# A change to a kernel

A Trainium2 kernel in raw Bass. Each change is traced through the code before it is run; then its result is given, and at the end why.

## The inputs

From the reference program:

~~~python
D_MODEL = 1024
BATCH = 1
SEQ = 256
DEPTH = 1
GRID_W = 64
CTX_LEN = 256
N_BRANCH = 3
D_BR = D_MODEL // 2
HY_ORDER = 2
HY_BANDS = 16
HY_POS_DIM = 1 + 2 * HY_BANDS
HY_FILTER_HID = 64
HY_DECAY_SLOW = 3.07
HY_DECAY_FAST = 15.35
FN_GROUPS = 4
FN_GROUP_W = D_BR // FN_GROUPS
ML_HEADS = 4
ML_HD = D_BR // ML_HEADS
ML_CHUNK = 128
ML_FGATE_LO = 3.0
ML_FGATE_HI = 6.0
P_HY = 3 * D_BR
P_FN = D_BR
P_ML = 4 * D_BR
P_MLG = 4 * ML_HEADS
P_GATE = N_BRANCH * D_MODEL
OFF_FN = P_HY
OFF_ML = OFF_FN + P_FN
OFF_MLG = OFF_ML + P_ML
OFF_GATE = OFF_MLG + P_MLG
P_TOT = OFF_GATE + P_GATE
MOE_GROUPS = 4
MOE_PER_GROUP = 4
MOE_EXPERTS = MOE_GROUPS * MOE_PER_GROUP
MOE_TOPK = 2
EXPERT_HID = D_MODEL // 4
EPS = 1e-6
DEPTH_2 = 2
HEAD_DIM = 64
D_MIX = D_MODEL
A_HEADS = (3 * D_MIX) // (8 * HEAD_DIM)
A_WIDTH = A_HEADS * HEAD_DIM
IDX_HEADS = 4
IDX_DIM = HEAD_DIM
DSA_TOPK_MAX = 256
B_HEADS = D_MIX // (4 * HEAD_DIM)
B_QK_DIM = HEAD_DIM // 2
B_WIDTH = B_HEADS * HEAD_DIM
def setup_inputs(seed=0):
    out = dict(first_inputs(seed))
    for name, value in second_inputs(seed + 1).items():
        if name != "x":
            out[name + "_2"] = value
    return out
def setup_inputs(seed=0):
    import zlib
    import numpy as np
    out = dict(_drawn_inputs(seed))
    spreads = {}
    factors = {'norm1_w': 3.059,
     'norm2_w': 5.322,
     'hy_f_freq': 3.845,
     'ml_conv_b': 8.0,
     'ml_norm_w': 5.69,
     'moe_rg_b': 8.0,
     'moe_re_b': 8.0,
     'diff_lambda_2': 3.7,
     'diff_subln_2': 8.0,
     'g_attn_2': 6.464,
     'g_ffn_2': 5.451,
     'g_final_2': 5.578}
    for name, (base, spread) in spreads.items():
        noise = np.random.default_rng([zlib.crc32(name.encode()), seed]).standard_normal(out[name].shape)
        drawn = base * np.exp(spread * noise) if base else spread * noise
        out[name] = __import__('jax').numpy.asarray(drawn.astype(out[name].dtype))
    for name, factor in factors.items():
        out[name] = (out[name] * factor).astype(out[name].dtype)
    return out
~~~

## The kernel

This version passes the check below. Parts that the changes do not touch are left out, as marked.

~~~python
import math
from contextlib import ExitStack
import concourse.bass as bass
import numpy as np
from concourse import mybir
F32 = mybir.dt.float32
I32 = mybir.dt.int32
ALU = mybir.AluOpType
ACT = mybir.ActivationFunctionType
AX = mybir.AxisListType
P = 128
T = 256
NT = T // P
D = 1024
KD = D // P
DBR = D // 2
# ... lines 17 to 27 left out
A_H, B_H, C_H, HD = 6, 4, 6, 64
# ... lines 29 to 37 left out
NS = 3
SLOT = 6144
CONST = {}
# ... lines 41 to 47 left out
NCONST = NTABLE
NEARLY, NFILTER = CONST["cs"][0], CONST["ict"][0]
COLS = [("c", "c", 0, 8), ("c_ctx", "c_ctx", 0, 8), ("c_2", "c_2", 0, 8), ("n1", "norm1_w", 0, 8), ("n2", "norm2_w", 0, 8),
        ("ga0", "g_attn_2", 0, 8), ("ga1", "g_attn_2", 8, 8), ("gf0", "g_ffn_2", 0, 8), ("gf1", "g_ffn_2", 8, 8),
        ("hcb", "hy_conv_b", 0, 12), ("mcb", "ml_conv_b", 0, 8), ("skip", "hy_skip", 0, 8),
        ("ab0", "ada_b", 0, 48), ("ab1", "b_ada_2", 0, 48), ("ab2", "b_ada_2", 48, 48),
        ("bz", "b_in", 0, 24), ("bg", "b_in", GATE0, 24),
        ("hcw", "hy_conv_w", 0, 108), ("mcw", "ml_conv_w", 0, 72)]
# ... lines 56 to 64 left out
def packed_columns(inputs):
    out = np.zeros((P, NCOL), np.float32)
    for name, src, at, n in COLS:
        flat = np.asarray(inputs[src], np.float32).reshape(-1)
        start = at if at >= GATE0 else at * P
        out[:, COL[name]:COL[name] + n] = flat[start:start + n * P].reshape(n, P).T
    gates = np.asarray(inputs["b_in"], np.float32)[0, MLG0:GATE0].reshape(2, 2, NH)
# ... lines 72 to 75 left out
def packed_filter(inputs):
    out = np.zeros((64, NFILT), np.float32)
    out[0:33, 0:64] = np.asarray(inputs["hy_f_w1"])[0]
    out[:, 64:128] = np.asarray(inputs["hy_f_w2"])[0]
    for i, name in enumerate(("hy_f_b1", "hy_f_b2", "hy_f_freq")):
        out[:, 128 + i] = np.asarray(inputs[name])[0]
    t = np.arange(T, dtype=np.float32) / np.float32(T)
    bands = np.linspace(1e-4, 15, 16, dtype=np.float32)
    ang = np.float32(2 * math.pi) * t[:, None] * bands[None, :]
    out[0:33, 131:131 + T] = np.concatenate([t[:, None], np.cos(ang), np.sin(ang)], -1).T
    return out
def packed_gate_columns(inputs):
    out = np.zeros((P, KD, 32), np.float32)
    w = np.asarray(inputs["w_in"], np.float32)[0, :, MLG0:GATE0]
    out[:, :, 0:16] = w.reshape(KD, P, 16).transpose(1, 0, 2)
    return out.reshape(P, KD * 32)
def packed_experts(inputs):
    def blocks(name):
        return np.asarray(inputs[name], np.float32)[0]
    def gate_up(gate, up, lo, hi):
        both = np.stack([gate[..., lo:hi], up[..., lo:hi]], -2)
        return np.ascontiguousarray(both.reshape(both.shape[0], KD, P, 2 * (hi - lo)))
    def down(w):
        return np.ascontiguousarray(w.reshape(w.shape[0], -1, 2, P, D).swapaxes(2, 3)).reshape(w.shape[0], -1, P, 2 * D)
    def grouped(w):
        return w.reshape(G1, 4, D, E1H).swapaxes(1, 2).reshape(G1, D, 4 * E1H)
    g2, u2 = blocks("w_exp_gate_2"), blocks("w_exp_up_2")
    return {"gate_up_1": gate_up(grouped(blocks("moe_w_gate")), grouped(blocks("moe_w_up")), 0, 4 * E1H),
            "down_1": down(blocks("moe_w_down").reshape(G1, 4 * E1H, D)),
# ... lines 105 to 110 stand in the diff
        o, w = CONST[name]
        blob[: a.shape[0], o:o + w] = a.reshape(a.shape[0], w)
    def rows(a):
        return a.reshape(NT, P, -1).transpose(1, 0, 2)
    put("ident", np.eye(P))
    put("ones", np.ones((P, P)))
    put("strips", (np.arange(P)[:, None] % 32 == np.arange(20)).astype(np.float32))
    t = np.arange(T, dtype=np.float32) / np.float32(T)
# ... lines 119 to 132 left out
    sel = np.zeros((P, 2, NH))
# ... lines 134 to 136 left out
    gsel = np.zeros((P, 2, 64))
# ... lines 138 to 142 left out
    put("tneg", -t.reshape(NT, P).T)
    inv = [1.0 / (500000.0 ** (np.arange(0, r, 2, dtype=np.float32) / r)) for r in (16, 8)]
    put("eps", np.full((P, 1), EPS))
    put("quarter", (np.arange(P)[:, None] // 32 == np.arange(4)).astype(np.float32))
    put("inv", np.tile(np.concatenate(inv).astype(np.float32), (P, 1)))
    return blob
G1 = E1 // 4
NA = 12
PASSES = ("q", "k", "kc", "v", "vc", "o", "vh", "x1", "x2", "fn")
IN1_UNIT = {"q": 0, "k": 1, "kc": 1, "v": 2, "vc": 2, "o": 3, "vh": 4, "x1": 5, "x2": 6, "fn": 7}
ROWS = ("v", "vc", "o")
ADA_UNITS = [("ada0", u) for u in range(NA)] + [("ada1", u) for u in range(NA)]
# ... lines 155 to 157 left out
NROW = 2 * NA - 4
SUMMED_AT = 128
C_AT = {"c_ctx": 0, "c": 6, "c_2": 26}
MERGE_ORDER = (2, 1, 0)
QUAD = 4608
def unit_order():
    loads, releases = ADA_UNITS[0:4], ADA_UNITS[0:4]
    for p, name in enumerate(PASSES):
        a, b = ADA_UNITS[4 + 2 * p:6 + 2 * p]
        unit = ("in1", IN1_UNIT[name])
        loads = loads + ([unit] if unit not in loads else []) + [a, b]
        held = [unit] if name not in ("k", "v") else []
        early = 5 + 2 * p not in SUMMED and 5 + 2 * p < LAST_STRIP
        releases = releases + [a] + ([b] + held if early else held + [b])
# ... lines 172 to 177 stand in the diff
ADA_GROUP = {3: 0, 7: 1, NCH - 1: 2}
def half_done(sem, p, half):
    name = PASSES[p]
# ... lines 181 to 183 left out
NCELL, CELL = 9, NS * SLOT // 9
CAP, NB = 96, 3
MOE_WIDTHS = {"moe1": (4 * E1H,), "moe2": (1024, 1024, 768)}
MOE_JOBS = {"moe1": G1, "moe2": E2}
def moe_steps(name):
    return [(j, c, w) for j in range(MOE_JOBS[name]) for c, w in enumerate(MOE_WIDTHS[name])]
def unit_plan():
    plan, n, wide = {}, 0, 0
    used, full, cfull = [0] * NCELL, [0] * NS, [0] * NCELL
    order = {unit: i + 1 for i, unit in enumerate(RELEASES)}
    at, quads = [0] * (NS * SLOT // 512), [0] * 4
    for name, j in LOADS:
        if name in ("merge", "out1"):
            s = wide % NS
            wide, full[s] = wide + 1, full[s] + 1
            span, count = range(12 * s, 12 * s + 12), full[s]
        else:
            s = min(range(4), key=lambda i: at[9 * i])
            quads[s] += 1
            span, count = range(9 * s, 9 * s + 9), quads[s]
        plan.setdefault(name, {})[j] = (s, max(at[i] for i in span), count)
        for i in span:
            at[i] = order[name, j]
    plan = {name: (tuple(units[j] for j in sorted(units)),) for name, units in plan.items()}
    n = len(RELEASES)
    used = [max(at[4 * c:4 * c + 4]) for c in range(NCELL)]
# ... lines 210 to 216 left out
    for name, count, body in STAGES:
        if body:
            steps = moe_steps(name)
            first, at, gu, dn = 3 * (wide % NS), 0, [], []
            for s in range(len(steps) + 1):
                if name == "moe2" and s and (s - 1) % 3 == 0:
                    first, at = (first + KD) % NCELL if s == 1 else first, 0
                if s < len(steps):
                    gu.append([narrow((first + at + k) % NCELL) for k in range(KD)])
                    at += KD
# ... lines 227 to 257 left out
IN1_COLS = (ML0, ML0 + DBR, ML0 + 2 * DBR, ML0 + 3 * DBR, 0, DBR, 2 * DBR, 3 * DBR)
# ... lines 259 to 261 left out
R_EXP, R_SQ, R_H3, R_DEC, R_FT, R_LAM = 6144, 6144, 10240, 3072, 14336, 15104
# ... lines 263 to 266 left out
R_MG, R_MA, R_MT, R_YA, R_HE, R_SE, R_ST, R_YE, R_IOTA, R_MW, R_YB, R_ROW = 0, 2048, 4096, 6144, 8192, 9728, 9920, 10944, 11968, 12096, 12288, 14400
# ... lines 268 to 271 left out
TURN_BANK = {"index": 4, "B": 4, "A0": 2, "A1": 7, "A2": 2, "C0": 2, "C1": 2, "C2": 2}
# ... lines 273 to 285 left out
def build(nc, A, blob_in, out):
    with ExitStack() as ctx:
        def sb(name, shape, dt=F32):
            return ctx.enter_context(nc.sbuf_tensor(name, shape, dt))
        sems = {}
        def sem(name):
            if name not in sems:
                sems[name] = ctx.enter_context(nc.semaphore(name))
            return sems[name]
        ring = sb("ring", [P, NS, SLOT])
        blob = sb("blob", [P, NCONST])
# ... lines 297 to 300 left out
        late = sb("late", [P, 2 * D])
# ... lines 302 to 337 left out
        ps = ctx.enter_context(nc.psum_tensor("ps", [P, 8, 512], F32))
        def const(name, n=P):
            o, w = CONST[name]
            return blob[0:n, o:o + w]
        def const2(name):
            return const(name).rearrange("p (b n) -> p b n", b=NT)
        def region(off, *shape):
            n = int(np.prod(shape))
            v = arena[:, off:off + n]
            if len(shape) == 1:
                return v
            names = "abcd"[:len(shape)]
            return v.rearrange(f"p ({' '.join(names)}) -> p {' '.join(names)}", **dict(zip(names, shape)))
# ... lines 351 to 361 left out
        gi, gf, gm, gB = (late[0:64, 512 * i:512 * (i + 1)] for i in range(4))
# ... lines 363 to 369 left out
        macc = late[:, :].rearrange("p (k n) -> p k n", k=KD)
        sgm = rowv[:, :].rearrange("p (i m n) -> p i m n", i=2, m=2)
        h3 = region(R_H3, NT, 2, 2, DBR)
        srow = region(R_SQ, 2 * DBR)
        xn2 = xn[:, :].rearrange("p (b n) -> p b n", b=NT)
        hTc = late[:, :].rearrange("p (k n) -> p k n", k=KD)
        all_ps = ps[:, :, :].rearrange("p b n -> p (b n)")
        full = [sem(f"slot{s}_full") for s in range(NS)]
        quad_full = [sem(f"quad{s}_full") for s in range(4)]
        quads = ring[:, :, :].rearrange("p s n -> p (s n)").rearrange("p (s n) -> p s n", s=4)
        cell_full = [sem(f"cell{c}_full") for c in range(NCELL)]
        cells = ring[:, :, :].rearrange("p s n -> p (s n)").rearrange("p (c n) -> p c n", c=NCELL)
# ... lines 382 to 388 left out
        one_head = [rowv[:, :].rearrange("p (h n) -> p h n", h=4), late[:, 0:D].rearrange("p (h n) -> p h n", h=4)]
# ... lines 390 to 399 left out
        fetch = [blob[0:CAP, CONST[name][0]:CONST[name][0] + D] for name in ("cs", "ict")]
        block = ctx.enter_context(nc.Block())
        @block.sync
        def _(sp):
            def enter(entry):
                s, free, _ = entry
# ... lines 406 to 415 stand in the diff
                                 w.rearrange("(k p) n -> p k n", p=P)).then_inc(full[s], 16)
                sp.dma_start(ring[:, s, 4096:SLOT].rearrange("p (k n) -> p k n", k=2),
                             wd.rearrange("(k p) n -> p k n", p=P)).then_inc(full[s], 16)
            def straight(name, j):
                if (name, j) in SUMS_BEFORE:
# ... lines 421 to 434 stand in the diff
                    o, w = IN2_COLS[j]
                    columns(s, A["w_in_2"][int(name[-1]), :, o:o + w], w)
                elif name.startswith("out2"):
                    columns(s, A["w_out_2"][int(name[-1]), :, h], 512)
                elif name == "ff":
                    chunk(s, A["w_ff_gate_2"][0, :, c], A["w_ff_up_2"][0, :, c], A["w_ff_down_2"][0, c, :])
                else:
                    gate_and_branch(s, j)
            def gate_and_branch(s, j):
                k, half = MERGE_ORDER[j // 2], j % 2
                src = A["w_in"][0, :, GATE0 + (2 * k + half) * 512:GATE0 + (2 * k + half + 1) * 512]
                dst = ring[:, s, 0:4096].rearrange("p (k n) -> p k n", k=KD)
                for a in (0, 4):
                    sp.dma_start(dst[:, a:a + 4, :],
                                 src[a * P:(a + 4) * P, :].rearrange("(k p) n -> p k n", p=P)).then_inc(full[s], 16)
                sp.dma_start(ring[:, s, 4096:SLOT].rearrange("p (k n) -> p k n", k=NBR),
                             A["w_branch"][0, k, :, half * 512:(half + 1) * 512].rearrange("(k p) n -> p k n", p=P)
                             ).then_inc(full[s], 16)
            for name, j in LOADS:
                straight(name, j)
            done = {}
            def gate_up_cell(name, step, k):
                job, c, width = moe_steps(name)[step]
                cell, free, _, _ = PLAN[name][0][step][k]
                sp.wait_ge(used, free)
                src = {"moe1": "gate_up_1", "moe2": ("gate_up_2", "gate_up_2", "gate_up_last")[c]}[name]
                src = A[src][job, c, k] if src == "gate_up_2" else A[src][job, k]
                sp.dma_start(cells[:, cell, 0:2 * width], src).then_inc(cell_full[cell], 16)
            def down_cell(name, step, m):
                job, c, width = moe_steps(name)[step]
                cell, free, _, _ = PLAN[name][1][step][m]
                sp.wait_ge(used, free)
                src = A["down_1"][job, m] if name == "moe1" else A["down_2"][job, 4 * c + m]
                sp.dma_start(cells[:, cell, :], src).then_inc(cell_full[cell], 16)
# ... lines 469 to 483 left out
            for b in range(NT):
                sp.wait_ge(sem("y_final"), b + 1)
                sp.dma_start(out[0, b * P:(b + 1) * P, :], xn2[:, b, :]).then_inc(sem("stored"), 16)
            sp.wait_ge(sem("stored"), 16 * NT)
        @block.gpsimd
        def _(pool):
            pool.dma_start(region(R_DEC, 2048), A["hy_decay"][0].rearrange("o d c -> (o d c)").partition_broadcast(P)
                           ).then_inc(sem("decay_in"), 16)
            pool.wait_ge(sem("half_mm"), 2)
            pool.dma_start(blob[:, NFILTER:NCONST], blob_in[:, NFILTER:NCONST]).then_inc(sem("rows_in"), 16)
            pool.dma_start(wmlg[:, :, :].rearrange("p k n -> p (k n)"), A["gate_columns"][:, :]).then_inc(sem("rows_in"), 16)
            pool.dma_start(rowv[:, :], A["b_in"][0, ML0 + 2 * DBR:MLG0].partition_broadcast(P)).then_inc(sem("rows_in"), 16)
            pool.dma_start(mlnw[:, :], A["ml_norm_w"][0].partition_broadcast(P)).then_inc(sem("rows_in"), 16)
            pool.dma_start(rb1[:, 0:4], A["moe_rg_b"][0].partition_broadcast(P)).then_inc(sem("rows_in"), 16)
            pool.dma_start(rb1[:, 4:20], A["moe_re_b"][0].partition_broadcast(P)).then_inc(sem("rows_in"), 16)
            pool.dma_start(rw[:, :, 0:4], A["moe_rg_w"][0].rearrange("(k p) n -> p k n", p=P)).then_inc(sem("rows_in"), 16)
            pool.dma_start(rw[:, :, 4:20], A["moe_re_w"][0].rearrange("(k p) n -> p k n", p=P)).then_inc(sem("rows_in"), 16)
            pool.dma_start(subln[:, :, :].rearrange("p a b -> p (a b)"),
                           A["diff_subln_2"].rearrange("a b -> (a b)").partition_broadcast(P)).then_inc(sem("rows_in"), 16)
            pool.dma_start(posi[:, :], A["positions_2"][0].rearrange("(b p) -> p b", p=P), allow_slow_non_contiguous=True).then_inc(sem("rows_in"), 16)
            pool.wait_ge(sem("hy_u"), 3)
            pool.dma_start(lamr[:, :, :, :].rearrange("p a b c -> p (a b c)"),
                           A["diff_lambda_2"].rearrange("a b c -> (a b c)").partition_broadcast(P)).then_inc(sem("rows_in"), 16)
            for name in ("moe1", "moe2"):
                for r0 in range(0, MOE_JOBS[name] * CAP, T):
                    r1 = min(r0 + T, MOE_JOBS[name] * CAP)
                    pool.dma_start(sorted_of[name][r0:r1, :], A["x"][0, 0:r1 - r0, :]).then_inc(sem(f"{name}_sorted"), 16)
            pool.wait_ge(sem("turned"), 6)
            pool.dma_start(late[:, 0:D], A["norm_f_w"].partition_broadcast(P)).then_inc(sem("late_in"), 16)
            pool.dma_start(late[:, D:2 * D], A["g_final_2"].partition_broadcast(P)).then_inc(sem("late_in"), 16)
            pool.wait_ge(sem("router_mm"), 1)
            pool.dma_start(rw[:, :, 0:E2], A["w_router_2"][0].rearrange("(k p) n -> p k n", p=P)).then_inc(sem("rows_in"), 16)
            for i, name in enumerate(("moe1", "moe2")):
                pool.wait_ge(sem("flag"), i + 1)
                over = pool.value_load(flags[P - 1:P, i:i + 1], min_val=0, max_val=1)
                with pool.If(over > 0):
                    pool.drain()
                with pool.Else():
# ... lines 522 to 535 left out
                    for t_ in range(picked[name]):
                        for b in range(NT):
                            dst = region((R_YA, R_YB)[t_], NT, D)[:, b, :]
# ... lines 539 to 541 left out
                pool.drain()
        @block.tensor
        def _(pe):
            mm = nc.tensor.matmul
            def busy(n, bank, at=0):
                for _ in range(n):
                    mm(ps[:, bank, at:at + T], const("ones"), blob[:, 0:T], start=True, stop=True)
# ... lines 549 to 552 left out
            def unit(entry):
                s, _, n = entry
                pe.wait_ge(full[s], DMA3 * n)
# ... lines 556 to 571 left out
            def gate_rows(a):
                pe.wait_ge(sem("diag"), a + 1)
                for g in range(16):
                    last = mm(ps[:, 4 + g // 4, (g % 4) * P:(g % 4 + 1) * P], const("ones"), xn[:, g * P:(g + 1) * P],
                              start=True, stop=True)
                last.then_inc(sem("gaterow_mm"), 1)
            def strip_rows(i):
# ... lines 579 to 584 left out
                pe.wait_ge(quad_full[s], DMA3 * n)
                at, rows = (0, 32) if i < 4 else (C_AT["c" if name == "ada0" else "c_2"] - (i - 4), NROW)
                for r in range(2):
                    for g in range(4):
                        k = 2 * g + r
                        last = mm(ps[32 * g:32 * g + rows, 2, :], cstrip[:, k, at:at + rows], quads[:, s, k * 512:(k + 1) * 512],
                                  start=r == 0 and i <= 4, stop=r == 1 and (i < 4 or i == LAST_STRIP))
                last.then_inc(sem("strip_mm") if i < 4 or i == LAST_STRIP else used, 1)
            def strip_columns(i):
                name, u = ADA_UNITS[i]
                s = PLAN[name][0][u][0]
                if i in SUMMED:
                    pe.wait_ge(sem("ada_sum"), SUMMED.index(i) + 1)
                    pe.wait_ge(sem("mod_in"), 1)
                    w, o, n = const("ones")[:, 0:1], SUMMED_AT + 4 * (i - 4), 1
                elif i < 4:
                    pe.wait_ge(sem("strip_in"), i + 1)
                    w, o, n = const("strips")[:, 0:C_AT["c"] + 1:C_AT["c"]], 8 * i, 2
                elif i == LAST_STRIP:
                    pe.wait_ge(sem("strip_in"), 5)
                    w, o, n = const("strips")[:, 0:NROW], 32, NROW
                else:
                    return
                for m in range(4):
                    if i == LAST_STRIP:
                        dst = ps[:, 3, o + m:o + m + 4 * NROW - 3:4]
                    else:
                        dst = ps[:, 3, o + n * m:o + n * m + n]
                    last = mm_strips(dst, quads[:, s, 4096 + m * P:4096 + (m + 1) * P], w, start=True, stop=True)
                last.then_inc(used, 1)
# ... lines 615 to 620 left out
            mm(ps[0:64, 0, 0:T], fw1, feats, start=True, stop=True).then_inc(sem("filter_mm"), 1)
            pe.wait_ge(sem("ident_in"), 16)
            pe.wait_ge(sem("c_act"), 1)
            strip_rows(0)
# ... lines 625 to 633 stand in the diff
            filter_rows(0, 1, 4)
            strip_rows(2)
            filter_rows(1, 0, 6)
            strip_columns(2)
# ... lines 638 to 645 stand in the diff
                    busy(fill[b], spare)
                    pe.wait_ge(sem("normed"), NT * i + b + 1)
                    for k in range(KD):
                        last = nc.tensor.transpose(ps[:, bank + k // 2, (k % 2) * T + b * P:(k % 2) * T + (b + 1) * P],
# ... lines 650 to 652 left out
            def hT_part(name, k):
                if k % 2 == 0:
                    pe.wait_ge(sem("hT_low" if k < KD // 2 else "hT_high"), 2 * TRS.index(name) + 1 + (k % 4) // 2)
            def rows_by(s, src, bank, n=512, name=None):
                for b in range(NT):
                    for k in range(KD):
                        if b == 0 and name:
                            hT_part(name, k)
# ... lines 661 to 668 stand in the diff
                for half in range(2):
                    if name in ROWS:
                        n_dve += 1
# ... lines 672 to 675 left out
            def bank_free(p, half):
# ... lines 677 to 679 left out
                else:
                    pe.wait_ge(sem("filter_h3"), 4)
            def source(p):
# ... lines 683 to 688 left out
            def piece(p, i):
                s, _, n = entries[IN1_UNIT[PASSES[p]]]
                if i == 0:
                    pe.wait_ge(quad_full[s], DMA3 * n)
                src, half = source(p), i // 2
                if i % 2 == 0:
                    bank_free(p, half)
                if PASSES[p] in ROWS:
                    for k in range(4 * (i % 2), 4 * (i % 2) + 4):
# ... lines 698 to 704 stand in the diff
                    last.then_inc(sem("half_mm"), 1)
                elif i == 3:
                    done_sem(p, last)
            def norm_of_filters():
                pe.wait_ge(sem("hT_low"), 4)
                pe.wait_ge(sem("hT_high"), 4)
                pe.wait_ge(sem("filter_sq"), 1)
                for o in range(2):
                    for g, (b, ri) in enumerate((b, ri) for b in range(NT) for ri in range(2)):
                        last = mm(ps[32 * g:32 * g + 32, 6 + o, :], const("ones")[:, 0:32], sq(b, o, ri), start=True, stop=True)
                last.then_inc(sem("filter_rows_mm"), 1)
            def norm_columns_of_filters():
                pe.wait_ge(sem("filter_rows_in"), 1)
                for c in range(2 * NBR):
                    last = mm_strips(ps[:, 6, c:c + 1], srow[:, c * P:(c + 1) * P], const("strips")[:, 0:1], start=True, stop=True)
                last.then_inc(sem("filter_ssum"), 1)
            def spectrum(i):
# ... lines 722 to 724 left out
                else:
                    pe.wait_ge(sem("kn_in"), 1)
                    pe.wait_ge(sem("spectra_tables_in"), 16)
# ... lines 728 to 732 left out
            def gate_rows_in():
                pe.wait_ge(sem("rows_in"), 16 * N_ROWS_IN)
                for i, src in enumerate((hTc, hT)):
# ... lines 736 to 741 left out
            def gates_apart():
                pe.wait_ge(sem("ml_ready"), 2)
                pe.wait_ge(sem("rows_in"), 16 * N_ROWS_IN)
                for i in range(2):
                    last = mm(ps[0:64, 4 + i, :], const("gsel")[:, 64 * i:64 * i + 64], gate_in, start=True, stop=True)
                last.then_inc(sem("gates_mm"), 1)
            def gate_columns():
# ... lines 749 to 791 left out
            def in_pass(p, between):
# ... lines 793 to 797 left out
                if a == 10:
                    busy(3, 5)
                strip_columns(a)
# ... lines 801 to 805 left out
                strip_columns(a + 1)
                between(3)
            def with_filters(i):
                if i == 1:
                    norm_of_filters()
                elif i == 3:
                    norm_columns_of_filters()
            def with_spectra(first):
                def between(i):
                    if i % 2:
                        spectrum(first + i // 2)
                return between
            def with_gates(i):
                if i == 0:
                    busy(3, 3, T)
                    gates_apart()
                elif i == 3:
                    gate_columns()
                    row_maxima(0)
                    ml_scores(0)
            def with_head(h):
# ... lines 827 to 830 left out
                    else:
                        ml_values(2 * h + i // 2)
                        if i == 3 and h < 3:
                            ml_scores(h + 1)
# ... lines 835 to 842 stand in the diff
            in_pass(2, with_spectra(0))
            in_pass(3, with_spectra(2))
            in_pass(4, nothing)
            gate_rows_in()
# ... lines 847 to 850 left out
            def gates_of(n):
                if n % 2 == 0:
                    unit(merge_entries[n // 2])
                if n >= 2:
                    pe.wait_ge(sem("mg_sig"), n - 1)
                elif n == 0:
# ... lines 857 to 866 left out
            def branch_of(n):
# ... lines 868 to 872 left out
                for i in range(2):
                    m = 2 * (n % 2) + i
                    for c in range(NBR):
                        o = 4096 + c * 512 + m * P
                        last = mm(ps[:, 2 * (n % 2) + 1, i * T:(i + 1) * T], ring[:, s, o:o + P], z[:, y0 + c, :],
# ... lines 878 to 882 left out
            def fnet_columns():
                pe.wait_ge(sem("z_in"), n_act)
                pe.wait_ge(sem("ml_h"), 8)
                for b in range(NT):
                    for g in range(4):
                        last = mm(ps[:, 4 + 2 * b + g // 2, (g % 2) * T:(g % 2 + 1) * T], z[:, ZFN + g, b * P:(b + 1) * P], const("ccsc"),
# ... lines 889 to 997 left out
            def moe_mm(name, i):
# ... lines 999 to 1033 left out
                def gather(j, x0):
# ... lines 1035 to 1037 left out
                    for k in range(KD):
                        dst = ps[:, x0 + k // 4, (k % 4) * CAP:(k % 4 + 1) * CAP]
# ... lines 1040 to 1059 left out
                def small():
                    gather(0, 3)
                    gathered = 1
                    for s in range(len(steps) + 1):
# ... lines 1064 to 1069 left out
                        job, c, width = steps[s] if s < len(steps) else (jobs, 0, 0)
# ... lines 1071 to 1141 left out
                pe.drain()
            def router(name, i):
                for r in range(2):
                    pe.wait_ge(sem("hT_high" if r else "hT_low"), 2 * TRS.index(name) + 2)
# ... lines 1146 to 1160 left out
            for l in range(2):
# ... lines 1162 to 1183 left out
                whole, first, second = range(KD), range(KD // 2), range(KD // 2, KD)
# ... lines 1185 to 1342 left out
                busy(4, 7)
# ... lines 1344 to 1348 left out
                def rows_turned(k):
                    if k in (0, 2, 3, 7):
                        pe.wait_ge(sem("yT"), 4 * l + {0: 1, 2: 2, 3: 3, 7: 4}[k])
                    elif k == 5:
# ... lines 1353 to 1355 left out
                if l == 0:
                    for c, entry in enumerate(PLAN["ff"][0]):
                        s = unit(entry)
                        chunk_mm(s, 2 * c + 2, c == 0, c == NCH - 1, group=ADA_GROUP.get(c))
            pe.wait_ge(sem("rows_in"), 16 * (N_ROWS_IN + 2))
            busy(2, 0)
            router("f1", 1)
            busy(6, 0)
            moe_mm("moe2", 1)
        @block.scalar
        def _(act):
            ac = nc.scalar.activation
            def sqrt_of(i, width, src, dst):
                act.wait_ge(sem("ms"), i)
                ac(dst, src, ACT.Sqrt).then_inc(sem("std"), 1)
            def row_std(src, b, at, scale=1.0):
                ac(region(R_MA, D), src[:, b, :], ACT.Square, scale=scale, accum_out=st[:, at + b:at + b + 1])
                act.drain()
                ac(st[:, at + 2 + b:at + 3 + b], st[:, at + b:at + b + 1], ACT.Sqrt, scale=1.0 / D, bias=const("eps")
                   ).then_inc(sem("row_std"), 1)
            def block_stds(c, again=False):
                ac(warm[:, :], const("ones")[:, 0:1], ACT.Sqrt)
# ... lines 1378 to 1381 left out
                        act.wait_ge(sem("row_scaled"), b + 1)
                        row_std(xn2, b, 8, st[:, 4 + b:5 + b])
            act.dma_start(colv[:, :], A["columns"][:, :]).then_inc(sem("cols_in"), 16)
            act.dma_start(blob[:, 0:NEARLY], blob_in[:, 0:NEARLY]).then_inc(sem("ident_in"), 16)
# ... lines 1386 to 1394 stand in the diff
                    last = ac(dst[:, k, :], ps[:, bank + k // 2, (k % 2) * T:(k % 2 + 1) * T], ACT.Identity,
                              bias=shift[:, k:k + 1], scale=gain[:, k:k + 1])
                    if k % 2:
                        last.then_inc(sem("hT_high"), 1)
            def strip_in(i):
# ... lines 1400 to 1402 left out
                ac(quads[:, s, 4096:4608], ps[:, 2, :], ACT.Copy).then_inc(sem("strip_in"), 1)
            std = st[:, 2:4]
            act.wait_ge(sem("cols_in"), 16)
            act.wait_ge(sem("cstrip_zero"), 1)
# ... lines 1407 to 1412 stand in the diff
            sqrt_of(1, 2, st[:, 0:2], std)
# ... lines 1414 to 1427 stand in the diff
                       "x1": (z[:, 4:8], 4), "x2": (z[:, 8:12], 8), "fn": (z[:, ZFN:ZFN + 4], 12)}
            def z_in(name, half):
                p = PASSES.index(name)
                act.wait_ge(*half_done(sem, p, half))
                dst, b0 = targets[name]
                for m in (2 * half, 2 * half + 1):
                    last = ac(dst[:, m, :], ps[:, half, (m % 2) * T:(m % 2 + 1) * T], ACT.Identity, bias=col("bz", b0 + m))
# ... lines 1435 to 1439 left out
            def ml_exp(j):
                act.wait_ge(sem("ml_w"), j + 1)
                w = xn[:, (j % 2) * 1024:(j % 2 + 1) * 1024]
                ac(w, w, ACT.Exp).then_inc(sem("ml_exp"), 1)
# ... lines 1444 to 1467 left out
            ac(gm, gf, ACT.Abs)
            act.drain()
            ac(gm, gm, ACT.Exp, scale=-1.0)
            act.drain()
            ac(gm, gm, ACT.Ln, bias=1.0).then_inc(sem("function_done"), 1)
            act.wait_ge(sem("ml_cols_mm"), 1)
            ac(en[:, :].rearrange("p (b d h) -> p b d h", b=NT, d=2),
               ps[:, 4, 0:128].rearrange("p (b d x) -> p b d x", b=NT, d=2)[:, :, :, 0:NH], ACT.Exp, scale=-1.0).then_inc(sem("ml_cols"), 1)
            ml_exp(0)
            for h, name in enumerate(("vh", "x1", "x2", "fn")):
# ... lines 1478 to 1514 left out
            ac(lamt[:, 0:4], lamt[:, 0:4], ACT.Exp).then_inc(sem("function_done"), 1)
# ... lines 1516 to 1523 left out
            def moe_silu(name, i):
# ... lines 1525 to 1536 left out
                def small():
                    he_in(0, 3)
                    for s in range(len(steps) + 1):
                        a0, x0 = 3 * (s % 2), 3 * ((s + 1) % 2)
                        if s < len(steps):
                            job, c, width = steps[s]
# ... lines 1543 to 1545 left out
                            for t_ in range(NB):
                                if s:
                                    act.wait_ge(sem(f"{name}_act"), NB * (s - 1) + t_ + 1)
                                ac(sg[:, t_, 0:width // 4], ps[:, a0 + t_, 0:width // 4], ACT.Silu).then_inc(sem(f"{name}_silu"), 1)
# ... lines 1550 to 1590 left out
                act.drain()
# ... lines 1592 to 1601 left out
            ac(rt[:, :, 31:32], rt[:, :, 30:31], ACT.Exp).then_inc(sem("rt_exp"), 1)
            moe_silu("moe1", 0)
            block_stds(1, again=True)
            for l in range(2):
# ... lines 1606 to 1615 left out
                def heads_in(name):
                    i0, i1 = TURNS[name]
                    act.wait_ge(sem("fm_mm"), turned_count(l, name))
                    at = TURN_BANK[name] * 512
                    ac(region(R_FM, NFM * T)[:, i0 * T:i1 * T], all_ps[:, at:at + (i1 - i0) * T], ACT.Copy).then_inc(sem("fm_in"), 1)
# ... lines 1621 to 1628 left out
                def probs_in(j):
# ... lines 1630 to 1632 left out
                    dst, src_ = pt[:, 0:heads * 2 * P], all_ps[:, 3072:3072 + heads * 2 * P]
                    if qb == 0:
                        dst, src_ = (t.rearrange("p (h s n) -> p h s n", s=2, n=P)[:, :, 0, :] for t in (dst, src_))
                    ac(dst, src_, ACT.Copy).then_inc(sem("pt_in"), 1)
# ... lines 1637 to 1706 left out
            ac(rt[:, :, 31:32], rt[:, :, 30:31], ACT.Exp).then_inc(sem("rt_exp"), 1)
# ... lines 1708 to 1710 left out
        def _(dve):
            v = nc.vector
            fence = dve.drain
# ... lines 1714 to 1727 left out
            def ada_sum(name, u):
                s, _, n = PLAN[name][0][u]
                of, ready = (ring, full) if name == "ada2" else (quads, quad_full)
                dve.wait_ge(ready[s], DMA3 * n)
# ... lines 1732 to 1759 left out
            def norm_columns(n, dst, gain, shift, bank=4):
                dve.wait_ge(sem("turned"), 2 * n - 1)
                for k in range(KD // 2):
                    last = v.tensor_scalar(dst[:, k, :], ps[:, bank + k // 2, (k % 2) * T:(k % 2 + 1) * T],
                                           gain[:, k:k + 1], shift[:, k:k + 1], ALU.mult, ALU.add)
                    if k % 2:
                        last.then_inc(sem("hT_low"), 1)
# ... lines 1767 to 1789 left out
                v.tensor_scalar(xn2[:, b, :], x[:, b, :], st[:, 4 + b:5 + b], None, ALU.mult).then_inc(sem("normed"), 1)
            for i, (b, o) in enumerate((b, o) for b in range(NT) for o in range(2)):
                bank = (0, 4, 6, 0)[i]
                dve.wait_ge(sem("filter_mm"), 3 + i)
# ... lines 1794 to 1802 stand in the diff
                fence()
                v.scalar_tensor_tensor(ga[:, 0:8], mod[:, 8:16], 1.0, col(gain, 0, 8), ALU.add, ALU.mult)
                fence()
            def ada_rest(a, gain):
# ... lines 1807 to 1811 left out
            def conv(blocks, j0, w, wcount, bias, acc):
# ... lines 1813 to 1816 left out
                for a, b in enumerate(blocks):
                    v.tensor_copy(acc[:, a], bc(col(bias, b).unsqueeze(2), P, GR, GW))
                fence()
                for dr in (-1, 0, 1):
                    for dc in (-1, 0, 1):
# ... lines 1822 to 1825 left out
                        for a, b in enumerate(blocks):
# ... lines 1827 to 1829 left out
                for a, b in enumerate(blocks):
# ... lines 1831 to 1838 left out
            def v_in(name, b):
                p = PASSES.index(name)
# ... lines 1841 to 1844 left out
            def o_in(b):
                dve.wait_ge(*half_done(sem, PASSES.index("o"), b))
                v.tensor_tensor(og[:, b, :], ps[:, b, :], rowv[:, DBR:2 * DBR], ALU.add).then_inc(sem("vo_in"), 1)
            dve.wait_ge(used, USED["ada0"][3])
            both = ps[:, 3, 0:32].rearrange("p (n i) -> p i n", i=2)
            v.tensor_copy(modc[:, :], both[:, 0, :])
            v.tensor_copy(modn[:, 0:16], both[:, 1, :]).then_inc(sem("mod_in"), 1)
            ada_first(0, "n1")
            v.tensor_tensor(modc[:, :], modc[:, :], col("ab0", 0, 16), ALU.add)
            fence()
# ... lines 1855 to 1860 stand in the diff
                    last = v.tensor_tensor(pq(b, o, 1), h3[:, b, o, 1, :], h3[:, b, o, 0, :], ALU.subtract)
            last.then_inc(sem("filter_pq"), 1)
            dve.wait_ge(sem("ctx_in"), 16)
            norm_rows(2, late[:, :].rearrange("p (b d) -> p b d", b=NT))
# ... lines 1865 to 1985 left out
            dve.wait_ge(used, USED["ada1"][NA - 1])
# ... lines 1987 to 2198 left out
            def moe_act(name, i, between):
# ... lines 2200 to 2238 left out
                def index():
                    if name == "moe1":
                        hot = [msk[:, :, 0:jobs]]
                    else:
                        hot = [rt[:, :, 48:48 + jobs], rt[:, :, 56:56 + jobs]]
                    v.tensor_scalar(w_all[:, 0, 0:jobs], iota[:, 0:jobs], float(CAP), -float(CAP) - 1.0, ALU.mult, ALU.add)
                    fence()
                    v.tensor_tensor(pos[:, :, 0:jobs], slots[:, :, 0:jobs],
                                    bc(w_all[:, 0, 0:jobs].unsqueeze(1), P, NT, jobs), ALU.add)
                    fence()
                    for t_, h in enumerate(hot):
                        for b in range(NT):
                            v.tensor_tensor_reduce(w_all[:, 1, 0:jobs], h[:, b, 0:jobs], pos[:, b, 0:jobs], 1.0, 0.0,
                                                   ALU.mult, ALU.add, rowx[:, 2 * t_ + b:2 * t_ + b + 1])
                            fence()
                    v.tensor_copy(rowj[:, 0:NT * len(hot)], rowx[:, 0:NT * len(hot)])
                    fence()
                    for t_, h in enumerate(hot):
                        for b in range(NT):
                            v.tensor_tensor_reduce(w_all[:, 1, 0:jobs - 1], h[:, b, 0:jobs - 1], pos[:, b, 0:jobs - 1], 1.0, 0.0,
                                                   ALU.mult, ALU.add, rowx[:, 2 * t_ + b:2 * t_ + b + 1])
                            v.tensor_scalar(roww[:, 2 * t_ + b:2 * t_ + b + 1], h[:, b, jobs - 1:jobs], -1.0, 1.0, ALU.mult, ALU.add)
                            fence()
                            if name == "moe2":
                                v.tensor_tensor(roww[:, 2 * t_ + b:2 * t_ + b + 1], roww[:, 2 * t_ + b:2 * t_ + b + 1],
                                                rt[:, b, 35 + t_:36 + t_], ALU.mult)
                    n = NT * len(hot)
                    v.tensor_copy(rowi[:, 0:n], rowx[:, 0:n]).then_inc(sem(f"{name}_index"), 1)
                    fence()
                def small():
                    he_in(0, 3)
                    index()
                    for s in range(len(steps) + 1):
                        a0, x0 = 3 * (s % 2), 3 * ((s + 1) % 2)
                        if s < len(steps):
                            job, c, width = steps[s]
# ... lines 2275 to 2301 left out
                    for b in range(NT):
                        dve.wait_ge(sem(f"{name}_spread"), 2 * b + 2)
                        rest = all_ps[:, b * D:(b + 1) * D]
# ... lines 2305 to 2401 left out
            for l in range(2):
# ... lines 2403 to 2405 left out
                def rotate(units, off, heads, w, half, f):
                    dve.wait_ge(sem("pj_in"), 12 * l + 2 * units)
                    rows = pj[:, :, off:off + heads * w].rearrange("p b (h n) -> p b h n", n=w)
                    x1, x2 = rows[:, :, :, 0:half], rows[:, :, :, half:2 * half]
# ... lines 2410 to 2464 left out
                def mask_scores(j):
# ... lines 2466 to 2471 left out
                    scale = float(32 if br == "B" else HD) ** -0.5
# ... lines 2473 to 2497 left out
                def outputs_in(j):
# ... lines 2499 to 2505 left out
                    dst = xn2[:, qb, c:c + heads * HD].rearrange("p (h n) -> p h n", n=HD)
# ... lines 2507 to 2604 left out
                    dve.wait_ge(used, USED["ff"][NCH - 1])
                    add_gated(1, 0, D, all_ps[:, 2048 + D:4096], 1).then_inc(sem("block_in"), 1)
                    for b in range(NT):
                        block_rows(9 + b, b)
# ... lines 2609 to 2615 stand in the diff
        "g_final_2"]
def kernel(**inputs):
    import concourse.bacc as bacc
    from concourse.bass_utils import run_bass_kernel_spmd
    nc = bacc.Bacc("TRN2", target_bir_lowering=False, num_devices=1)
    arrays, aps = {}, {}
    for name in _INS:
        a = np.ascontiguousarray(inputs[name])
# ... lines 2624 to 2630 stand in the diff
    tables = nc.dram_tensor("in_tables", (P, NTABLE), F32, kind="ExternalInput").ap()
    out = nc.dram_tensor("out_y", (1, T, D), F32, kind="ExternalOutput").ap()
    build(nc, aps, tables, out)
    got = run_bass_kernel_spmd(nc, [arrays], core_ids=[0])
    return got.results[0]["out_y"]
~~~

## The check

Each version is built for the chip and then run in the instruction-level simulator with its race detector on. The run must end, and the outputs must be finite and agree with the reference within bounds. A version can fail by a data race, a semaphore race, a deadlock, NaN or inf, wrong values, a read of memory that it has not written, or a refusal by the build. The simulator fills memory that was never written with NaN and refuses most reads of bytes that still belong to an earlier tile.

## Change 1, to the kernel above

~~~diff
--- before.py
+++ after.py
@@ -105,6 +105,14 @@
             "gate_up_2": np.stack([gate_up(g2, u2, 0, 1024), gate_up(g2, u2, 1024, 2048)], 1),
             "gate_up_last": gate_up(g2, u2, 2048, FF),
             "down_2": down(blocks("w_exp_down_2"))}
+def packed_units(inputs):
+    first, rest, w = (np.asarray(inputs[n], np.float32)[0] for n in ("ada_w", "w_ada_2", "w_in"))
+    source = {"ada0": (first, lambda j: 512 * j), "ada1": (rest, lambda j: 512 * j), "in1": (w, lambda j: IN1_COLS[j])}
+    out = np.zeros((len(QUAD_UNITS), P, KD, 512), np.float32)
+    for i, (name, j) in enumerate(QUAD_UNITS):
+        a, at = source[name]
+        out[i] = a[:, at(j):at(j) + 512].reshape(KD, P, 512).swapaxes(0, 1)
+    return out.reshape(len(QUAD_UNITS), P, KD * 512)
 def shape_constants():
     blob = np.zeros((P, NTABLE), np.float32)
     def put(name, a):
@@ -172,6 +180,7 @@
     rest = [("merge", j) for j in range(6)] + [("out1", j) for j in range(2)]
     return loads + rest, releases + rest
 LOADS, RELEASES = unit_order()
+QUAD_UNITS = [unit for unit in LOADS if unit[0] in ("ada0", "ada1", "in1")]
 STAGES = ([("moe1", 12 * G1, 1), ("in2_0", 6, 0), ("ada2", 1, 0), ("out2_0", 2, 0)]
           + NCH * [("ada2", 1, 0), ("ff", 1, 0)] + [("in2_1", 6, 0), ("out2_1", 2, 0), ("moe2", 35 * E2, 1)])
 SUMS_BEFORE = {}
@@ -406,10 +415,13 @@
                 if free:
                     sp.wait_ge(used, free)
                 return s
-            def columns(s, src, width, of=ring, ready=full):
-                dst = of[:, s, 0:KD * width].rearrange("p (k n) -> p k n", k=KD)
+            def columns(s, src, width):
+                dst = ring[:, s, 0:KD * width].rearrange("p (k n) -> p k n", k=KD)
                 for a, b in ((0, 3), (3, 6), (6, 8)):
-                    sp.dma_start(dst[:, a:b, :], src[a * P:b * P, :].rearrange("(k p) n -> p k n", p=P)).then_inc(ready[s], 16)
+                    sp.dma_start(dst[:, a:b, :], src[a * P:b * P, :].rearrange("(k p) n -> p k n", p=P)).then_inc(full[s], 16)
+            def quad(s, src):
+                for a, b in ((0, 3), (3, 6), (6, 8)):
+                    sp.dma_start(quads[:, s, a * 512:b * 512], src[:, a * 512:b * 512]).then_inc(quad_full[s], 16)
             def chunk(s, wg, wu, wd):
                 for i, w in enumerate((wg, wu)):
                     sp.dma_start(ring[:, s, i * 2048:(i + 1) * 2048].rearrange("p (k n) -> p k n", k=KD),
@@ -421,14 +433,10 @@
                     sp.wait_ge(sem("ada_sum"), len(SUMMED) + SUMS_BEFORE[name, j])
                 s = enter(PLAN[name][0][j])
                 h, c = slice(j * 512, (j + 1) * 512), slice(j * CH, (j + 1) * CH)
-                if name == "ada0":
-                    columns(s, A["ada_w"][0, :, h], 512, quads, quad_full)
-                elif name == "ada1":
-                    columns(s, A["w_ada_2"][0, :, h], 512, quads, quad_full)
+                if (name, j) in QUAD_UNITS:
+                    quad(s, A["quad_units"][QUAD_UNITS.index((name, j))])
                 elif name == "ada2":
                     columns(s, A["w_ada_2"][1, :, h], 512)
-                elif name == "in1":
-                    columns(s, A["w_in"][0, :, IN1_COLS[j]:IN1_COLS[j] + 512], 512, quads, quad_full)
                 elif name == "out1":
                     columns(s, A["w_out"][0, :, h], 512)
                 elif name.startswith("in2"):
@@ -625,9 +633,9 @@
             pe.wait_ge(sem("filter_h"), 1)
             mm(ps[0:64, 1, 0:T], fw2, fb, start=True, stop=True).then_inc(sem("filter_mm"), 1)
             strip_columns(0)
-            busy(7, 7)
             strip_rows(1)
             strip_columns(1)
+            busy(4, 7)
             pe.wait_ge(sem("filter_h"), 2)
             pe.wait_ge(sem("w3_in"), 16)
             filter_rows(0, 0, 0)
@@ -638,8 +646,6 @@
             pe.wait_ge(sem("filter_h3"), 1)
             filter_rows(1, 1, 0)
             strip_rows(3)
-            strip_columns(3)
-            pe.wait_ge(sem("filter_h3"), 3)
             def turn(name, bank=4, fill=(0, 0), spare=0):
                 i = TRS.index(name)
                 for b in range(NT):
@@ -661,8 +667,10 @@
                         last = mm(ps[:, bank + b, 0:n], src[:, k, b * P:(b + 1) * P], w512(s, k, 0, n, n),
                                   start=k == 0, stop=k == KD - 1)
                 return last
+            pe.wait_ge(sem("filter_h3"), 3)
             turn("x1")
-            busy(3, 2)
+            strip_columns(3)
+            busy(4, 2)
             entries = PLAN["in1"][0]
             taken, mms, n_act, n_dve, n_half = [], [], 0, 0, 0
             for name in PASSES:
@@ -698,7 +706,9 @@
                         last = mm(ps[:, half, :], src[:, k, half * P:(half + 1) * P], quads[:, s, k * 512:(k + 1) * 512],
                                   start=k == 0, stop=k == KD - 1)
                 else:
-                    for k in range(KD):
+                    for k in ((0, 1, 4, 5, 2, 3, 6, 7) if p == i == 0 else range(KD)):
+                        if p == i == 0:
+                            hT_part("x1", k)
                         last = mm(ps[:, half, (i % 2) * T:(i % 2 + 1) * T], quads[:, s, k * 512 + i * P:k * 512 + (i + 1) * P],
                                   src[:, k, :], start=k == 0, stop=k == KD - 1)
                 if i == 1:
@@ -835,8 +845,6 @@
                 return between
             def nothing(i):
                 return None
-            pe.wait_ge(sem("hT_low"), 2)
-            pe.wait_ge(sem("hT_high"), 2)
             in_pass(0, nothing)
             turn("ctx")
             in_pass(1, with_filters)
@@ -1386,9 +1394,6 @@
             act.dma_start(h_flat[0:64, 0:NFILT], A["filter"][:, :]).then_inc(sem("filter_in"), 16)
             act.dma_start(x[:, :, :], A["x"][0].rearrange("(b p) d -> p b d", p=P)).then_inc(sem("x_in"), 16)
             act.dma_start(fw3, A["hy_f_w3"][0]).then_inc(sem("w3_in"), 16)
-            act.dma_start(late[:, :].rearrange("p (b d) -> p b d", b=NT),
-                          A["ctx"][0].rearrange("(b p) d -> p b d", p=P)).then_inc(sem("ctx_in"), 16)
-            act.dma_start(blob[:, NEARLY:NFILTER], blob_in[:, NEARLY:NFILTER]).then_inc(sem("spectra_tables_in"), 16)
             def turned(n, dst, gain, shift, bank=4):
                 act.wait_ge(sem("turned"), 2 * n)
                 for k in range(KD // 2, KD):
@@ -1407,6 +1412,12 @@
             for i, name in enumerate(("c", "c_ctx", "c_2")):
                 ac(cstrip[:, :, C_AT[name]], col("c", 8 * i, 8), ACT.Silu)
             ac(cact[:, :], col("c", 0, 24), ACT.Silu).then_inc(sem("c_act"), 1)
+            act.wait_ge(sem("decay_in"), 16)
+            act.wait_ge(sem("ident_in"), 16)
+            ac(region(R_DEC, 2048), region(R_DEC, 2048), ACT.Abs)
+            act.drain()
+            for b in range(NT):
+                ac(region(R_EXP + 2048 * b, 2048), region(R_DEC, 2048), ACT.Exp, scale=const("tneg")[:, b:b + 1]).then_inc(sem("decay"), 1)
             act.wait_ge(sem("filter_a"), 1)
             ac(fb, fa, ACT.Sin).then_inc(sem("filter_h"), 1)
             strip_in(0)
@@ -1414,14 +1425,11 @@
             act.wait_ge(sem("filter_a"), 2)
             ac(fc, fa, ACT.Sin).then_inc(sem("filter_h"), 1)
             strip_in(1)
-            act.wait_ge(sem("decay_in"), 16)
-            act.wait_ge(sem("ident_in"), 16)
-            ac(region(R_DEC, 2048), region(R_DEC, 2048), ACT.Abs)
-            act.drain()
-            for b in range(NT):
-                ac(region(R_EXP + 2048 * b, 2048), region(R_DEC, 2048), ACT.Exp, scale=const("tneg")[:, b:b + 1]).then_inc(sem("decay"), 1)
             strip_in(2)
+            act.dma_start(late[:, :].rearrange("p (b d) -> p b d", b=NT),
+                          A["ctx"][0].rearrange("(b p) d -> p b d", p=P)).then_inc(sem("ctx_in"), 16)
             strip_in(3)
+            act.dma_start(blob[:, NEARLY:NFILTER], blob_in[:, NEARLY:NFILTER]).then_inc(sem("spectra_tables_in"), 16)
             act.wait_ge(sem("gains"), 1)
             turned(1, hT, ga, mod)
             targets = {"q": (z[:, ZQ:ZQ + 4], 16), "k": (z[:, ZK:ZK + 4], 20), "kc": (kc, 20), "vh": (z[:, 0:4], 0),
@@ -1794,9 +1802,6 @@
                 dve.wait_ge(sem("decay"), b + 1)
                 v.tensor_tensor(h3[:, b, o, :, :].rearrange("p d n -> p (d n)"), ps[:, bank:bank + 2, :].rearrange("p a n -> p (a n)"),
                                 region(R_EXP + 2048 * b + 1024 * o, 1024), ALU.mult).then_inc(sem("filter_h3"), 1)
-            fence()
-            v.memset(h3[0:1, 0, :, 1, :], 0.0)
-            fence()
             def ada_first(a, gain):
                 fence()
                 v.tensor_tensor(mod[:, 0:16], modn[:, 0:16], col(f"ab{a}", 0, 16), ALU.add)
@@ -1855,6 +1860,8 @@
             v.scalar_tensor_tensor(gac[:, :], modc[:, 8:16], 1.0, col("n1", 0, 8), ALU.add, ALU.mult).then_inc(sem("gains"), 1)
             fence()
             norm_columns(1, hT, ga, mod)
+            v.memset(h3[0:1, 0, :, 1, :], 0.0)
+            fence()
             for o in range(2):
                 for b in range(NT):
                     v.tensor_tensor(pq(b, o, 0), h3[:, b, o, 0, :], h3[:, b, o, 1, :], ALU.add)
@@ -2609,7 +2616,7 @@
             router2()
             moe_act("moe2", 1, last_scaled)
             last_rows(1)
-_INS = ["x", "c", "ctx", "c_ctx", "ada_w", "ada_b", "norm1_w", "norm2_w", "w_in", "b_in", "hy_conv_w", "hy_conv_b", "hy_f_w1",
+_INS = ["x", "c", "ctx", "c_ctx", "ada_b", "norm1_w", "norm2_w", "w_in", "b_in", "hy_conv_w", "hy_conv_b", "hy_f_w1",
         "hy_f_b1", "hy_f_w2", "hy_f_b2", "hy_f_w3", "hy_f_freq", "hy_decay", "hy_skip", "ml_conv_w", "ml_conv_b",
         "ml_norm_w", "w_branch", "w_out", "moe_rg_w", "moe_rg_b", "moe_re_w", "moe_re_b", "norm_f_w", "c_2", "positions_2", "w_in_2", "w_out_2", "diff_lambda_2", "diff_subln_2",
         "w_ada_2", "b_ada_2", "g_attn_2", "g_ffn_2", "w_ff_gate_2", "w_ff_up_2", "w_ff_down_2", "w_router_2",
@@ -2624,7 +2631,7 @@
         arrays[f"in_{name}"] = a
         aps[name] = nc.dram_tensor(f"in_{name}", a.shape, mybir.dt.from_np(a.dtype), kind="ExternalInput").ap()
     for name, a in (("columns", packed_columns(inputs)), ("filter", packed_filter(inputs)),
-                    ("gate_columns", packed_gate_columns(inputs)), *packed_experts(inputs).items()):
+                    ("gate_columns", packed_gate_columns(inputs)), ("quad_units", packed_units(inputs)), *packed_experts(inputs).items()):
         arrays[f"in_{name}"] = a
         aps[name] = nc.dram_tensor(f"in_{name}", a.shape, F32, kind="ExternalInput").ap()
     arrays["in_tables"] = shape_constants()
~~~

### Trace

1. Hunks in order.
 - `packed_units` and `QUAD_UNITS`: host array of (units, 128, 4096).
 - `columns` loses its quad arguments. `quad` writes `quads[:, s, 0:4096]` and increments `quad_full`.
 - `straight`: the ada0, ada1 and in1 branches become one.
 - PE: `busy(7, 7)` becomes a later `busy(4, 7)`. `strip_columns(3)` goes behind `turn("x1")`, and the `filter_h3` wait stays ahead of the turn. `busy(4, 2)` follows.
 - `piece`: new k order and `hT_part` waits for the first piece. Two hT waits before `in_pass(0)` go.
 - ACT: ctx and table loads are issued later, and the decay Exp earlier.
 - DVE: the `h3` memset moves behind `norm_columns(1, ...)`.
 - `_INS` drops `ada_w`, and the array list gains `quad_units`.

2. Does the packed layout match the matmul reads? The source slice is 1024 by 512. `reshape(KD, P, 512).swapaxes(0, 1)` gives element [p, k, n] = w[128k+p, n]. The old load used `"(k p) n -> p k n"`, which is the same mapping. For the first unit, columns are 0:512. For a middle unit, in1 j=4 uses `IN1_COLS[4]` = 0. For the last ada1 unit, j=11 gives 5632:6144, the end of a 6*D-wide matrix. `IN1_COLS` is a module name resolved only when `packed_units` is called. The layout agrees.

3. Are all units present once? `loads` begins with four ada0 units. Ten passes add `ADA_UNITS[4+2p:6+2p]`, reaching index 23, so there are 24 ada units. in1 is guarded by `unit not in loads`, so j=0..7 gives 8. The array has 32 rows of 128 by 4096 F32. `index` is unique.

4. Do the counts and bounds hold? `quad` issues pieces 0:1536, 1536:3072 and 3072:4096, each +16, so 48 per unit, as three pieces did before. The slot is 4608 wide, so the strip area 4096:4608 is untouched. Both sides are 2-D [128, width] F32. `enter` still performs the `used` wait. Printed uses of `A["ada_w"]` are all gone, while `w_in` and `w_ada_2` remain for merge and ada2.

5. Early PE order: can `strip_rows(1)` overwrite bank 2 while ACT copies it? `strip_columns(0)` waits `strip_in` >= 1 first, and that increment is on ACT's copy of bank 2. Next, `strip_columns(1)` waits `strip_in` >= 2. ACT reaches it after `filter_a` 2, which follows the second filter matmul already issued before `strip_columns(0)`. `busy(4, 7)` writes bank 7 before `filter_rows(1, 0, 6)` gives banks 6 and 7 their first filter data. No cycle or bank overlap appears.

6. The new turn: transposes fill banks 4 to 7. Those banks held filter blocks 1 (banks 4, 5) and 2 (banks 6, 7). The DVE loop uses `bank = (0, 4, 6, 0)[i]`, and `filter_h3` >= 3 covers i=0, 1, 2. The wait stands before the turn, so those reads are complete.

7. Could moving `strip_columns(3)` deadlock? DVE waits `used` for `USED["ada0"][3]` before the gains. The turn needs `normed` 1 and 2 and `filter_h3` 3. In DVE program order the printed `normed` increment stands before the filter loop, and the loop stands before that `used` wait. DVE's fourth filter step needs `filter_rows(1, 1, 0)`, issued earlier on PE. ACT's `strip_in(3)` needs `strip_rows(3)`, also earlier. Thus PE turns, then reaches `strip_columns(3)`, which waits `strip_in` 4 and increments `used` fourth. The turn increments no `used`, so the release order is preserved.

8. `busy(4, 2)` writes bank 2. Is ACT still reading it? The preceding `strip_columns(3)` waited `strip_in` 4, which closes the read. The strip matmuls write bank 3, columns 24:32, while DVE's `both` read of bank 3 waits for their `used` increment.

9. First piece: `hT_part("x1", k)` at k=0 waits low >= 1, k=4 waits high >= 1, k=2 waits low >= 2, k=6 waits high >= 2. The order 0,1,4,5,2,3,6,7 has start at the first and stop at the last. DVE increments after k=1 and 3, ACT after k=5 and 7, so each wait covers its pair. The engines are in-order, so a count of 1 means the first pair of blocks. Later pieces follow with all four counts met. `turn("ctx")` comes after pass 0, so banks 4 to 7 have been evacuated.

10. What else did the removed waits cover? They implied `mod_in` and that bank 3 had been read. `strip_columns` for a summed unit waits `mod_in` itself, and the final strip comes far later. `strip_rows(4)` uses bank 2, whose reader closed in step 8. Banks 0 and 1 are guarded by `bank_free`, with `filter_h3` >= 4 in its printed else branch. Part of that function and of `in_pass` is left out, though nothing printed relies on the removed waits.

11. ACT decay: it reads R_DEC 3072:5120 after `decay_in` and writes 6144:10240 after `ident_in` supplies `tneg`. Each comes from a DMA that needs nothing from ACT's later work. A drain separates Abs from Exp. Could R_EXP overlap filter operands? It is now unordered with the first filter matmul. `fw3` and `fc` were already read by PE without ordering against this Exp, so they are disjoint. The placements of `h_flat`, `fa` and `fb` are left out, and no printed line shows an overlap.

12. Later DMAs: ctx fills `late` and increments `ctx_in`, which DVE awaits before its use. The tables fill NEARLY:NFILTER, and `spectrum` waits `spectra_tables_in`. ACT reaches both issues because strips 2 and 3 need only earlier PE work. PE's ctx turn comes after pass 0. No cycle.

13. DVE memset: it zeros one partition row of `h3`, then fences, then the pq add and subtract read it. Is the filter-loop write ordered before the memset? `ada_first` begins with `fence()`, and others follow, so yes. `norm_columns` writes hT, not h3. Would another engine read the row between? A reader waiting only `filter_h3` would already have raced with the old memset. The squares' wait is left out. The printed increment `filter_pq` comes after the new position.

14. Weighing: the riskiest new access is the first pass-0 read of hT without the broad waits. `hT_part("x1", k)` closes it per pair. The next is R_EXP written earlier, open only in omitted placement lines. The DVE and PE ordering around `strip_columns(3)` has no cycle. No fault is found in the printed lines, so a pass is expected.

Verdict before the run: it passes the check (chance of passing: 83 in 100).

### Result

The version passed the check. It also gave the right result on a Trainium2 chip.

## Why change 1 passed

A near version failed with a data race:

~~~text
PsumBankConflict: PSUM bank conflict (core 0): Activation READ(ps) and the earlier PE WRITE(ps) both use PSUM bank 7, partitions 0-31, and nothing orders them: the earlier instruction is PE instruction #130 and engine Activation is only synchronized with PE instructions through #126.
Prior Instruction I-1317 :  PE Matmult out=[dt.float32@ps_set+3584:[[4096, 128], [1, 256]]] in=[dt.float32@blob_set:[[5303, 128], [1, 256]], dt.float32@blob_set+128:[[5303, 128], [1, 128]]] start_tensor_calc=True stop_tensor_calc=True tile_size=(128, 128) tile_position=(0, 0) 
[cut]
~~~

From that version to this one:

~~~diff
--- before.py
+++ after.py
@@ -671,5 +671,5 @@
             turn("x1")
             strip_columns(3)
-            busy(4, 7)
+            busy(4, 2)
             entries = PLAN["in1"][0]
             taken, mms, n_act, n_dve, n_half = [], [], 0, 0, 0
~~~

The weak place is the filler matmuls behind `turn("x1")`. The call `turn(name, bank=4, ...)` puts the transposes in banks 4 to 7. `turned(1, hT, ga, mod)` on ACT then reads `ps[:, bank + k // 2, ...]` for k = 4 to 7, which is banks 6 and 7. The fillers write columns 0:256 of their bank, and PE waits for none of those reads before issuing them.

`busy(4, 2)` keeps them in bank 2. Its last outside reader is the copy in `strip_in(3)`. `strip_columns(3)`, just ahead, waits `strip_in` for 4, so that copy has finished. The matmuls of `strip_columns(3)` themselves write bank 3.

The near version has `busy(4, 7)` there, the only differing line. Its message names an earlier PE `Matmult` at `ps_set+3584`, which is 7 × 512 and so bank 7, 256 columns wide, with operands from `blob_set`: a filler. It also names an Activation read of `ps`, likely the one in `turned`. Activation is synchronized with PE only through #126, and the filler is #130. The read could also see filler results in place of the transposes in columns 0:256 of bank 7. That nothing orders the pair comes from the message. The PSUM page gives the rule that two engines may not use one bank and quadrant at once.

The `busy(4, 7)` behind `strip_columns(1)` stands before the filter and transpose data reach bank 7.

The trace in hindsight. Step 8 decided it: bank 2, with `strip_in` 4 closing the ACT read. Step 6 gave the other half, transposes in banks 4 to 7, but the trace never said that fillers in bank 7 would hit ACT's later reads. Step 14 ranked the first hT read as riskiest, while the near run shows the filler bank to be the tight spot. Step 11 rests on left-out placements of `h_flat`, `fa` and `fb`, and on an inference about `fw3` and `fc`. Step 7's "The turn increments no `used`" and step 10's reading of `bank_free` and `in_pass` also rest partly on left-out lines. The pass settles these doubts for the checker, and the reported chip run gave the right result.

To carry over. When filler matmuls are placed after transposes or other PSUM writes, check that they write no columns another engine has yet to read and that any later read of their bank by another engine is ordered behind them, and find the PE wait that covers the bank's last reader before them.
